# A change to a kernel

A Trainium2 kernel in raw Bass. Each change is traced through the code before it is run; then its result is given, and at the end why.

## The inputs

From the reference program:

~~~python
D_MODEL = 1024
BATCH = 1
SEQ = 256
DEPTH = 2
HEAD_DIM = 64
MIX_WIDTH = D_MODEL
DIFF_WIDTH = MIX_WIDTH // 2
MOBA_WIDTH = MIX_WIDTH - DIFF_WIDTH
DIFF_HEADS = DIFF_WIDTH // (2 * HEAD_DIM)
DIFF_V_DIM = 2 * HEAD_DIM
MOBA_HEADS = MOBA_WIDTH // HEAD_DIM
PROJ_WIDTH = 3 * DIFF_WIDTH + 3 * MOBA_WIDTH
N_BIAS_HEADS = DIFF_HEADS + MOBA_HEADS
D_FF = ((8 * D_MODEL // 3 + 127) // 128) * 128
CONV_WIDTH = 3
DIFF_Q_BLOCK = 128
MOBA_BLOCK = 256
MOBA_TOPK = 3
MOBA_Q_CHUNK = 64
REL_BUCKETS = 32
REL_MAX_EXACT = REL_BUCKETS // 2
REL_MAX_DISTANCE = 1024
NORM_EPS = 1e-6
GRID_W = 64
CTX_LEN = 256
CONV_W = 1024
CONV_K = 3
N_HEADS = 8
N_KV_HEADS = 2
HEAD_DIM_2 = 128
GROUP = N_HEADS // N_KV_HEADS
Q_BLOCK = 128
ROPE_THETA = 10000.0
ROPE_AXIS_DIM = HEAD_DIM_2 // 2
ROPE_PAIRS = ROPE_AXIS_DIM // 2
ATTN_SCALE = HEAD_DIM_2 ** -0.5
GLA_HEADS = 4
GLA_DK = D_MODEL // 2
GLA_DV = D_MODEL
GLA_DKH = GLA_DK // GLA_HEADS
GLA_DVH = GLA_DV // GLA_HEADS
GLA_RANK = 16
def setup_inputs(seed=0):
    out = dict(first_inputs(seed))
    for name, value in second_inputs(seed + 1).items():
        if name != "x":
            out[name + "_2"] = value
    return out
def setup_inputs(seed=0):
    import zlib
    import numpy as np
    out = dict(_drawn_inputs(seed))
    spreads = {}
    factors = {'qk_norm_g': 3.873,
     'diff_subln_g': 4.694,
     'ln_ffn_g': 3.244,
     'conv_b': 3.219,
     'g_post_2': 16.659,
     'q_norm_g_2': 33.803,
     'k_norm_g_2': 30.843,
     'b_decay_fwd_2': 21.482,
     'b_decay_bwd_2': 8.0,
     'gla_norm_g_2': 32.101,
     'b_gate_2': 8.0}
    for name, (base, spread) in spreads.items():
        noise = np.random.default_rng([zlib.crc32(name.encode()), seed]).standard_normal(out[name].shape)
        drawn = base * np.exp(spread * noise) if base else spread * noise
        out[name] = __import__('jax').numpy.asarray(drawn.astype(out[name].dtype))
    for name, factor in factors.items():
        out[name] = (out[name] * factor).astype(out[name].dtype)
    return out
~~~

## The kernel

This version passes the check below. Parts that the changes do not touch are left out, as marked.

~~~python
import concourse.bass as bass
from concourse import mybir
import math
from itertools import chain
import numpy as np
F32 = mybir.dt.float32
F32R = mybir.dt.float32r
U8 = mybir.dt.uint8
I32 = mybir.dt.int32
ALU = mybir.AluOpType
ACT = mybir.ActivationFunctionType
AX = mybir.AxisListType
ADD, SUB, MUL, MAX, MIN = ALU.add, ALU.subtract, ALU.mult, ALU.max, ALU.min
EPS = 1e-6
BUCKET_STARTS = list(range(17)) + [21, 27, 35, 46, 59, 77, 99, 128, 166, 216]
FF_TILES = 22
PCOLS = {}
_at = 0
for _name, _n in (("ln_attn", 16), ("ln_ffn", 16), ("qkg", 8), ("subg", 2), ("cw", 2 * 3 * 44), ("cb", 88),
                  ("c", 16), ("b_ada", 48), ("g_pre", 16), ("g_post", 16), ("cw2", 48), ("glag", 4),
                  ("b_gate", 48), ("b_dec", 16)):
# ... lines 22 to 25 left out
LEVELS = (64, 32, 16, 8, 4, 2, 1)
SPANS = 8
ASC = 128 ** -0.5
# ... lines 29 to 36 stand in the diff
BESIDE = (11, 12, 14, 15, 17, 18, 20, 21, 22, 23)
EARLY_Y = 22
BEHIND = ((0, 0), (0, 1, 0), (0, 0), (0, 2, 0, 0), (3,), (), (), ())
LEAD = ((5, 3), (1, 1))
# ... lines 41 to 43 left out
PF = 2
# ... lines 45 to 53 left out
        self.eng, self.met, self.last = eng, {}, None
        self.counts = isinstance(eng, Counter)
    def tick(self, signal, *names):
        signal.n += signal.step
        for name in names:
            signal.at[name] = signal.n
        self.last = (signal, signal.n)
        return signal.sem, signal.step
    def free(self, bank, name):
        self.last = (bank, bank.at[name])
        return bank.sem, 1
    def wait_ge(self, signal, name):
        value = name if isinstance(name, int) else signal.at.get(name, 1) if self.counts else signal.at[name]
        if self.met.get(id(signal), 0) < value:
            self.met[id(signal)] = value
            self.eng.wait_ge(signal.sem, value)
# ... lines 70 to 76 left out
    for _ in g:
# ... lines 78 to 98 left out
def gla_full(s, l):
    return s == 0 or l == 0
class Schedule:
    def __init__(self, order):
        self.order, self.used, self.steps, self.use = order, [], [], {}
        self.free, self.let_at, self.uses = [True] * 8, [0] * 8, [[] for _ in range(8)]
# ... lines 105 to 109 left out
    def add(self, *step):
        self.steps.append(step)
    def take(self, ring, name):
        b = min((b for b in ring if self.free[b]), key=lambda b: self.let_at[b])
        self.free[b] = False
        self.use[name] = (b, len(self.uses[b]) + 1, self.uses[b][-1] if self.uses[b] else None)
        self.uses[b].append(name)
        return name
    def give(self, name):
        b = self.use[name][0]
        assert self.uses[b][-1] == name
        self.free[b] = True
        self.let_at[b] = max(self.let_at) + 1
# ... lines 123 to 164 left out
    def group_n(self, key, name, g, tiles, ring, src, by_tile=False, ahead=PF, cut=False, made=()):
        for t in tiles:
            self.take(ring, key + (t,))
        if by_tile:
            us = [self.get_w(name, g * 4 + u) for u in range(4)]
            for t in tiles:
                at = 0
                if cut and t == tiles[-1]:
                    at = 2
                    self.add("gn_tile", key, t, us[:at], src, True, 0)
                    for u in us[:at]:
                        self.put_w(u)
                    yield None
                self.add("gn_tile", key, t, us[at:], src, t == tiles[-1], at)
                if t == tiles[-1]:
                    for u in us[at:]:
                        self.put_w(u)
                    if ahead:
                        self.split_upto(self.gets - 1 + ahead)
                yield t
            return
        for i in range(4):
            u = self.next_made(made) if made else self.get_w(name, g * 4 + i)
            self.add("gn", key, i, u, tiles, src)
            self.put_w(u)
            yield
    def norm(self, tag, ring, side=(), ahead=0):
        side = iter(side)
        self.add("stats", tag)
        for _ in range(ahead):
            next(side, None)
        for _ in self.products(tag, ring):
            next(side, None)
        drain(side)
    def norm_late(self, tag, ring, side=(), ahead=0):
        side = iter(side)
        for _ in range(ahead):
            next(side, None)
        for _ in self.products(tag, ring):
# ... lines 204 to 211 left out
        for _ in range(5):
            next(group)
        self.load_upto(self.gets + NR - 1)
        for kt, _ in enumerate(self.products(tag, [b for b in LOW7 if b not in ada_ring])):
# ... lines 216 to 228 left out
        for n, _ in enumerate(self.fill(1)):
# ... lines 230 to 241 left out
    def products(self, tag, ring, first=None):
# ... lines 243 to 265 left out
        for _ in range(groups):
# ... lines 267 to 270 left out
    def ada_ve(self, ring):
        def end(g):
# ... lines 273 to 354 left out
    def begin(self):
        ring = (2, 3, 4, 5, 6)
# ... lines 357 to 387 left out
    def block1(self, l):
# ... lines 389 to 395 left out
        for n, _ in enumerate(rows):
# ... lines 397 to 430 left out
        for j in range(FF_TILES + 2):
# ... lines 432 to 450 left out
            if j == 2 and l == 1:
                self.add("stats", "c0")
                context = self.products("c0", LO4)
            if 5 <= j < 13 and l == 1:
                next(context)
# ... lines 456 to 465 left out
    def gla_queries(self, l, src):
        for ft in range(4):
            u = self.get_w(f"wgq{l}", ft)
            n = self.take(LOW6 if l else ALL8, ("gq", l, ft))
            self.add("gq", l, ft, u, src)
# ... lines 471 to 536 stand in the diff
                u = self.get_w(f"wa{l}", {"b": 0, "c": 8, "x": 16, "z": 24}[nm] + ft)
                n = self.take(ring, ("ba", l, ft, nm))
                self.add("ba_mm", l, ft, nm, u, 0)
# ... lines 540 to 579 left out
    def heads_last(self, H):
# ... lines 581 to 599 left out
        for i, which in enumerate(("kv", "q0", "q1")):
# ... lines 601 to 603 left out
            if i < 2:
                weave(self.group_n(("q", l, i), f"wq{l}", i, (0, 1), HI4 if i else (2, 3), H), norms)
                drain(turns(which, LO4))
# ... lines 607 to 630 left out
        for step, ft in todo:
# ... lines 632 to 657 left out
        for ft in range(8):
# ... lines 659 to 681 left out
    def block2(self, l):
        last = l == 1
        tlist = (0, 1) if last else (0, 1, 2, 3)
        H = ("x1", "c1") if last else ("x0", "c0")
# ... lines 686 to 689 left out
        if not last:
            self.limit = self.gets + EARLY - 1
            for ft in range(EARLY):
                self.take((0, 1, 2, 3), ("gk", l, ft))
# ... lines 694 to 699 left out
        self.add("mark", f"proj{l}")
        for ft, u in enumerate(early):
# ... lines 702 to 704 left out
            self.add("gk", l, ft)
            self.give(("gk", l, ft))
        u = self.get_w(f"wr{l}", 0)
        n = self.take(ALL8, ("wr", l))
# ... lines 709 to 726 stand in the diff
                self.add("gv", l, g, t)
                self.give(("gv", l, g, t))
        self.add("mark", f"br{l}")
        weave(self.branch_a(l, LO4), scan, RA[l])
        self.add("mark", f"kv{l}")
        weave(self.group_n(("kv", l), f"wkv{l}", 0, (0, 1, 2, 3), HI4, H), self.conv_split(l), 2)
        self.add("mark", f"out{l}")
        self.add("gate_bias", l)
        if last:
            self.heads_last(H)
        else:
            self.heads_first(H, tlist)
        self.gate_z(l, "b", LO4)
        if not last:
            self.add("mark", "tables")
            self.add("tables", 1)
        more = iter(()) if last else self.ada_ve(HI4)
        weave(self.branch_out(l, 1, LO4), more, 1, 17)
        self.gate_z(l, "c", LO4)
# ... lines 746 to 760 left out
        for g in range(2):
            ring = ALL8 if last else (LO4, HI4)[g]
# ... lines 763 to 784 left out
        for kt, _ in enumerate(self.products("x1", LOW6)):
# ... lines 786 to 809 left out
class Common:
    def __init__(self, sb, banks, args, out, sched, signals, reads):
        self.sb, self.banks, self.args, self.out, self.sched = sb, banks, args, out, sched
        self.signals, self.reads, self.marks = signals, reads, {}
    def P(self, name):
        return self.banks[self.sched.use[name][0]]
    def read(self, name):
        return self.reads[self.sched.use[name][0]], name
    def par(self, name, i=0, n=1):
        c = PCOLS[name] + i
        return self.sb["PAR"][:, c:c + n]
# ... lines 821 to 832 left out
    def mark(self, name, engine, lane):
# ... lines 834 to 868 left out
def tensor_program(pe, k):
    T, sb, sched, s = pe.eng, k.sb, k.sched, k.signals
    mm = s["mm"]
# ... lines 872 to 874 left out
        before = sched.use[name][2]
# ... lines 876 to 883 left out
    def rows(src, kt):
# ... lines 885 to 888 left out
        if src[0] == "AB":
            _, l, w = src
# ... lines 891 to 928 left out
        P = bank(key + (t,))
# ... lines 930 to 936 left out
        P = bank(name)
        for _ in range(n):
            T.matmul(P[:, 0:128], IDENT, IDENT, start=True, stop=True)
    def warm_one(name, n):
        P = bank(name)
        pe.wait_ge(s["const_dve"], "one")
        for _ in range(n):
            T.matmul(P[:, :], V(sb["ONE"][:, 0:1], [0, 128]), V(sb["ONE"][:, 0:1], [0, 512]), start=True, stop=True)
    def prod(tag, kt):
        name = ("prod", tag, kt)
        P = bank(name)
        _, DG, _ = norm_tiles(sb, tag)
# ... lines 949 to 962 left out
    def ada_mm(g, i, u):
        raw, _, _, _ = k.slot(u)
        P = bank(("ada", g))
# ... lines 966 to 974 left out
        P = k.P(("ada", g))
# ... lines 976 to 982 left out
        P = bank(("adv", g, st))
# ... lines 984 to 988 left out
        P = bank(("bias",))
# ... lines 990 to 994 left out
        P = bank(name)
# ... lines 996 to 1003 left out
        st, fam = u % 8, u // 8
        half, ft = st % 2, st // 2
        P = bank(("sc", l, u))
# ... lines 1007 to 1015 left out
        P = bank(("tr", l, u))
# ... lines 1017 to 1024 left out
        P = bank(("pv", l, u // 4))
# ... lines 1026 to 1036 left out
        P = bank(("yT", l, k2))
# ... lines 1038 to 1044 left out
        P = bank(("up", l, j))
# ... lines 1046 to 1048 left out
    def down(l, j, u):
# ... lines 1050 to 1053 left out
        for t in range(2):
            for g in range(2):
# ... lines 1056 to 1058 left out
                end = j == FF_TILES - 1
# ... lines 1060 to 1064 left out
    def rank(l, u, src):
        P = bank(("wr", l))
# ... lines 1067 to 1076 left out
        P = k.P(("gk", l, ft))
# ... lines 1078 to 1083 left out
    def gq(l, ft, u, src):
        n = 256 if l else 512
        P = bank(("gq", l, ft))
        m = turned(P[:, 0:n], *halves(u), src, 0, n)
        m.then_inc(*pe.tick(mm, ("w", u), ("gq", l, ft)))
    def gdec(l, st, i):
        P = bank(("gd", l, st, i))
        d, hp = i // 2, i % 2
# ... lines 1092 to 1094 left out
        for hh in range(2):
# ... lines 1096 to 1099 left out
    def gprod(l, st, j):
# ... lines 1101 to 1103 left out
        for hp in range(2):
# ... lines 1105 to 1126 left out
    def gke(l, i):
        d, hp = i // 2, i % 2
        M = sb["GW"][:, KB if d else KF, :].rearrange("p (h n) -> p h n", h=4)
        P = bank(("ke", l, i))
        pe.wait_ge(s["gla_act"], ("K", l, 1))
        pe.wait_ge(s["gla_dve"], ("WK", l, 1, SPANS))
        for hh in range(2):
# ... lines 1134 to 1136 left out
    def gst(l, i):
        hp = i % 2
        P = bank(("st", l, i))
# ... lines 1140 to 1143 left out
        for hh in range(2):
# ... lines 1145 to 1149 left out
    def gout(l, st, h):
        P = bank(("go", l, st, h))
        for hp in range(2):
# ... lines 1153 to 1168 left out
    def ba_mm(l, ft, nm, u, part):
        NT = 256 if l else 512
        P = bank(("ba", l, ft, nm))
# ... lines 1172 to 1177 left out
        P = bank(("hT", l, which, h))
# ... lines 1179 to 1183 left out
    def gate(l, bi, ft, u):
        NT = 256 if l else 512
        P = bank(("mg", l, bi, ft))
        m = turned(P[:, 0:NT], *halves(u), ("x1", "c1") if l else ("x0", "c0"), 0, NT)
        m.then_inc(*pe.tick(mm, ("w", u), ("mg", l, bi, ft)))
    def branch(l, bi, ft, u):
        NT = 256 if l else 512
        P = bank(("br", l, bi, ft))
# ... lines 1192 to 1194 left out
        st, h, t = jobs2(l)[j]
        nk, k0 = (512, 0) if st == 0 else (256, 256)
        c = st * 256 + t * 128
        P = bank(("s2", l, j))
# ... lines 1199 to 1204 left out
        P = bank(("t2", l, j))
# ... lines 1206 to 1210 left out
        st, h, t = jobs2(l)[j]
        nk, k0 = (2, 2) if st else (4, 0)
        P = bank(("o2", l, j // 2))
# ... lines 1214 to 1220 left out
    def z(l, w, ft, u):
        NT = 256 if l else 512
        P = bank(("z", l, w, ft))
# ... lines 1224 to 1227 left out
        P = bank(("og", l, ft))
# ... lines 1229 to 1234 left out
        P = bank(("gr", l, st, hf))
# ... lines 1236 to 1254 left out
    return next((p for p in reversed(turned[:turned.index(u)]) if prob_slot(p) == prob_slot(u)), None)
# ... lines 1256 to 1294 left out
def scalar_program(act, k):
    A, sb, sched, s, par = act.eng, k.sb, k.sched, k.signals, k.par
    mm = s["mm"]
# ... lines 1298 to 1314 left out
    def split(u):
        raw, hi, _, _ = k.slot(u)
        before = sched.slot_before[u]
# ... lines 1318 to 1334 left out
    def stats(tag):
        junk, _, i = norm_tiles(sb, tag)
# ... lines 1337 to 1347 left out
    def prod(tag, kt):
        name = ("prod", tag, kt)
        P = k.P(name)
        if tag[0] in "af":
            act.wait_ge(mm, name)
            A.activation(HH[:, kt, 0:256], P[:, 0:256], ACT.Copy,
                         scale=par("ln_attn" if tag[0] == "a" else "ln_ffn", int(tag[1]) * 8 + kt)).then_inc(
                *act.tick(s["norm_act"], ("h", tag, kt)))
            return
        l, st = int(tag[1]), int(tag[0] == "c")
# ... lines 1358 to 1402 left out
        before = prob_slot_before(u)
# ... lines 1404 to 1424 left out
    def up(l, j):
        P, C, i = k.P(("up", l, j)), sb["FC"], j % 2
        for side in range(2):
# ... lines 1428 to 1435 left out
            A.activation(C[:, i, side, :], P[:, side * 256:side * 256 + 256], ACT.Identity,
                         scale=par("cw", (l * 3 + 2) * 44 + ft), bias=par("cb", l * 44 + ft)).then_inc(
                *act.tick(s["ffn_act"], ("c", l, j, side)))
        act.wait_ge(s["ffn_dve"], ("cv", l, j))
        A.activation(sb["FT"][:, i, :], C[:, i, 0, :], ACT.Tanh, scale=0.5).then_inc(
# ... lines 1441 to 1465 left out
    def spill2():
# ... lines 1467 to 1469 left out
        for st in range(2):
            A.dma_start(xscr(st), sb["XS"][:, 2 * st:2 * st + 2, :]).then_inc(*act.tick(s[f"spill{st}"]))
    def wdec(l):
# ... lines 1473 to 1477 left out
        A.dma_start(sb["WRAW"][:, :], k.args["wdec"][l, :, :]).then_inc(*act.tick(s["wdec"], ("l", l)))
    def rank(l, u, src):
        k.past(act, f"proj{l}")
        act.wait_ge(s["wdec"], ("l", l))
# ... lines 1482 to 1486 left out
    def gk(l, ft):
        act.wait_ge(mm, ("gk", l, ft))
        k.past(act, f"proj{l}")
        A.activation(sb["GK"][:, ft, :], k.P(("gk", l, ft))[:, :], ACT.Copy, scale=1.0).then_inc(
            *act.free(*k.read(("gk", l, ft))))
    def gq(l, ft, u, src):
        n = 256 if l else 512
        act.wait_ge(mm, ("gq", l, ft))
# ... lines 1495 to 1501 left out
        A.activation(sb["GQ"][:, ft, 0:n], k.P(("gq", l, ft))[:, 0:n], ACT.Copy, scale=ASC).then_inc(
            *act.free(*k.read(("gq", l, ft))))
    def gv(l, g, t):
        act.wait_ge(mm, ("gv", l, g, t))
        k.past(act, f"proj{l}")
        A.activation(sb["GV"][:, t, g * 512:(g + 1) * 512], k.P(("gv", l, g, t))[:, :], ACT.Copy,
                     scale=1.0).then_inc(*act.free(*k.read(("gv", l, g, t))))
    def gdec2(l, st):
        for d in range(2):
            e = sb["E4"][:, 2 * d:2 * d + 2, :].rearrange("p a n -> p (a n)")
            act.wait_ge(s["gla_dve"], ("z", l, st, d))
            A.activation(e, e, ACT.Exp, scale=-1.0).then_inc(*act.tick(s["gla_act"], ("ex", l, st, d)))
    def gln(l, st):
        for d in range(2):
            e = sb["E4"][:, 2 * d:2 * d + 2, :].rearrange("p a n -> p (a n)")
            act.wait_ge(s["gla_act"], ("ex", l, st, d))
# ... lines 1518 to 1523 stand in the diff
            A.activation(et, et, ACT.Exp, scale=1.0 / 16).then_inc(*act.tick(s["gla_act"], ("et", l, st, d)))
    def ginit(l, st):
# ... lines 1526 to 1531 stand in the diff
            A.activation(sb["GW"][:, kind, :].rearrange("p (h n) -> p h n", h=4),
                         sb["GK"][:, :, st * 256:(st + 1) * 256], ACT.Copy, scale=1.0).then_inc(
                *act.tick(s["gla_act"], *([("K", l, st)] if kind == KB else [])))
    def gwiden(l, st, j):
        if not gla_full(st, l) or j >= SPANS - 2:
            return
        act.wait_ge(s["gla_dve"], ("WK", l, st, j + 1))
        if j:
            act.wait_ge(mm, ("gp", l, st, j, 1))
        h = 2 ** (j + 1)
        A.activation(sb["KC"][:, :, :], V(sb["GW"][:, KF, 0:1], [2 * h, 512 // h], [(KB - KF) * 1024 + h, 2], [1, h]),
                     ACT.Copy, scale=1.0).then_inc(*act.tick(s["gla_act"], ("C", l, st, j + 1)))
    def keep(l, st, j):
        if j < SPANS - 1:
            return
        for hp in range(2):
            name = ("gp", l, st, j, hp)
            act.wait_ge(mm, name)
            k.past(act, f"gla{l}{st}")
            A.activation(sb["ATX"][:, hp * 4:hp * 4 + 4, :], k.P(name)[:, :].rearrange("p (a n) -> p a n", a=4),
                         ACT.Copy, scale=1.0).then_inc(*act.free(*k.read(name)))
    def gke(l, i):
        act.wait_ge(mm, ("ke", l, i))
        if gla_full(1, l):
            act.wait_ge(mm, ("gp", l, 1, SPANS - 1, 1))
        else:
            act.wait_ge(s["gla_dve"], ("la", l, 1, 1))
        A.activation(sb["KE"][:, i, :, :].rearrange("p a n -> p (a n)"), k.P(("ke", l, i))[:, :], ACT.Copy,
                     scale=1.0).then_inc(*act.free(*k.read(("ke", l, i))))
    def gst2(l, i):
        d, hp = i // 2, i % 2
        act.wait_ge(mm, ("st", l, i))
        k.past(act, f"gla{l}1")
        A.activation(sb["ST"][:, d, hp * 2:hp * 2 + 2, :].rearrange("p a n -> p (a n)"), k.P(("st", l, i))[:, :],
                     ACT.Copy, scale=1.0).then_inc(*act.free(*k.read(("st", l, i))))
    def gout2(l, st, h):
        act.wait_ge(mm, ("go", l, st, h))
        A.activation(V(sb["GV"][:, st * 2, h * 256:h * 256 + 1], [1024, 2], [1, 256]),
                     k.P(("go", l, st, h))[:, :].rearrange("p (t n) -> p t n", t=2), ACT.Copy, scale=1.0).then_inc(
            *act.free(*k.read(("go", l, st, h))))
    def gsq(l, st):
        k.past(act, f"gla{l}{st}")
        for t in range(2):
            for h in range(4):
                act.wait_ge(*k.read(("go", l, st, h)))
                act.wait_ge(*act.last)
                A.activation(sb["SQ2"][:, :], sb["GV"][:, st * 2 + t, h * 256:(h + 1) * 256], ACT.Square, scale=1.0,
                             accum_out=sb["GSS"][:, 0, t * 4 + h:t * 4 + h + 1]).then_inc(
                    *act.tick(s["gla_act"], ("gs", l, st, t * 4 + h)))
    def branch_tiles(l, ft):
        NT = 256 if l else 512
# ... lines 1583 to 1588 left out
    def ba_c(l, ft):
        c, _, _, NT = branch_tiles(l, ft)
# ... lines 1591 to 1594 left out
    def ba_x(l, ft):
        _, u, cv, _ = branch_tiles(l, ft)
        act.wait_ge(*k.read(("ba", l, ft, "x")))
        tile_before(l, ft)
        A.activation(cv, u, ACT.Copy, scale=par("cw2", (l * 3 + 1) * 8 + ft)).then_inc(
            *act.tick(s["branch_act"], ("cv", l, ft)))
    def ba_z(l, ft):
        c, _, _, NT = branch_tiles(l, ft)
# ... lines 1603 to 1606 left out
    def split_a(l, kt):
        NT = 256 if l else 512
# ... lines 1609 to 1614 left out
        P = k.P(name)
# ... lines 1616 to 1633 left out
    def gate(l, bi, ft, u):
        NT = 256 if l else 512
# ... lines 1636 to 1668 left out
        st, h, t = jobs2(l)[j]
# ... lines 1670 to 1674 left out
    def z(l, w, ft, u):
        NT = 256 if l else 512
# ... lines 1677 to 1684 left out
    def split_z(l, w, ft):
        NT = 256 if l else 512
        if w == "b":
            act.wait_ge(s["branch_dve"], ("zv", l, ft))
        else:
            act.wait_ge(*k.read(("og", l, ft)))
# ... lines 1691 to 1698 left out
    def split_s(l, kt):
        NT = 256 if l else 512
# ... lines 1701 to 1711 left out
        x_square(l, 0, t)
    def x_out(l, t):
        x_square(l, 1, t)
# ... lines 1715 to 1721 stand in the diff
            "split_z": split_z, "gate_row": gate_row, "split_s": split_s, "x_half": x_half, "x_out": x_out}
    for step, *a in sched.steps:
        if step == "mark":
            k.mark(a[0], "act", act)
# ... lines 1726 to 1731 left out
def vector_program(dve, k):
    W, sb, sched, s, par = dve.eng, k.sb, k.sched, k.signals, k.par
    mm = s["mm"]
# ... lines 1735 to 1753 left out
        W.scalar_tensor_tensor(out=t, in0=t, scalar=-10 / 3, in1=t, op0=ADD, op1=MUL).then_inc(*dve.tick(signal))
        dve.wait_ge(*dve.last)
        W.scalar_tensor_tensor(out=y, in0=t, scalar=5.0, in1=y, op0=ADD, op1=MUL).then_inc(*dve.tick(signal))
# ... lines 1757 to 1759 left out
        W.scalar_tensor_tensor(out=t, in0=t, scalar=-0.5 * c ** 2, in1=x, op0=MUL, op1=MUL).then_inc(
            *dve.tick(signal))
        dve.wait_ge(*dve.last)
        W.scalar_tensor_tensor(out=dst, in0=t, scalar=1.5, in1=y, op0=ADD, op1=MUL).then_inc(
            *dve.tick(signal, name))
# ... lines 1765 to 1768 left out
        W.scalar_tensor_tensor(out=CS[:, 1, :], in0=CS[:, 0, :], scalar=1.0, in1=par("c", 0, 16), op0=ADD,
                               op1=MUL).then_inc(*dve.tick(s["const_dve"]))
# ... lines 1771 to 1776 left out
    def picks():
        c, I = s["const_dve"], sb["IDENT"]
        W.memset(sb["CSP"][:, :, :], 0.0).then_inc(*dve.tick(c))
        dve.wait_ge(s["par"], 32)
# ... lines 1781 to 1785 left out
    def lam(l):
# ... lines 1787 to 1803 left out
        W.tensor_scalar(sm[:, 6:7], par("qkg", l * 4), 0.125, None, MUL).then_inc(*dve.tick(c))
        W.tensor_scalar(sm[:, 7:8], par("qkg", l * 4 + 2), 0.125, None, MUL).then_inc(*dve.tick(c))
        W.tensor_scalar(sm[:, 8:9], par("subg", l), 1.0 - lam_init, None, MUL).then_inc(*dve.tick(c, ("cols", l)))
# ... lines 1807 to 1810 left out
        before = sched.slot_before[u]
# ... lines 1812 to 1819 left out
    def ada_turn(g):
        P = k.P(("ada", g))
        dve.wait_ge(mm, ("ada", g))
        W.tensor_tensor(MT[:, 0, 4 * g:4 * g + 4, :], P[:, 256:264].rearrange("p (j s) -> p j s", j=4),
                        V(par("b_ada", 4 * g, 4), [1, 4], [0, 2]), ADD).then_inc(*dve.free(*k.read(("ada", g))))
        if g == 3:
            for i in range(4):
                dve.wait_ge(*k.read(("ada", i)))
            W.scalar_tensor_tensor(out=sb["GP"][:, 0, :, :], in0=MT[:, 0, 8:16, :], scalar=1.0,
                                   in1=V(par("g_pre", 0, 8), [1, 8], [0, 2]), op0=ADD, op1=MUL).then_inc(
# ... lines 1830 to 1855 left out
        W.tensor_reduce(out=V(MT[:, 1, 4 * g:4 * g + 1, st], [2, 4]),
                        in_=k.P(name)[:, :].rearrange("p (a n) -> p a n", a=4), axis=AX.X, op=ADD,
                        negate=None).then_inc(*dve.free(*k.read(name)))
    def adv_fin():
# ... lines 1860 to 1862 left out
        W.tensor_tensor(MT[:, 1, :, :], MT[:, 1, :, :], V(par("b_ada", 24, 24), [1, 24], [0, 2]), ADD).then_inc(
            *dve.tick(s["const_dve"]))
        dve.wait_ge(*dve.last)
        W.scalar_tensor_tensor(out=sb["GP"][:, 1, :, :], in0=MT[:, 1, 8:16, :], scalar=1.0,
                               in1=V(par("g_pre", 8, 8), [1, 8], [0, 2]), op0=ADD, op1=MUL).then_inc(
# ... lines 1868 to 1875 left out
        W.scalar_tensor_tensor(out=junk[:, i, :], in0=x, scalar=1.0, in1=x, op0=MUL, op1=MUL,
                               accum_out=sb["SS"][:, t:t + 1]).then_inc(*dve.tick(n, ("sq", tag)))
# ... lines 1878 to 1894 left out
        P = k.P(name)
# ... lines 1896 to 1902 left out
        l, st = int(tag[1]), int(tag[0] == "c")
# ... lines 1904 to 1946 left out
    def scores(l, u):
        LG, fam, st = sb["E3"][:, u % 4, :], u // 8, u % 8
# ... lines 1949 to 1959 left out
        for i, c, strip in ((0, slice(0, 128), slice(128, 256)), (1, slice(128, 384), slice(0, 256))):
            W.tensor_tensor_reduce(out=LG[:, c], in0=k.P(name)[:, c], in1=sb["BIAS"][:, hb, strip], scale=-1.0,
                                   scalar=3.0e38, op0=ADD, op1=MIN, accum_out=R[:, 0, 2 * u + i:2 * u + i + 1]).then_inc(
# ... lines 1963 to 1976 left out
        W.scalar_tensor_tensor(out=R[:, 3, o:o + 2], in0=R[:, 2, o:o + 2], scalar=sb["SM"][:, 5:6],
                               in1=R[:, 1, o - 2:o], op0=MUL, op1=MUL).then_inc(*dve.tick(v))
# ... lines 1979 to 1997 left out
        W.tensor_reduce(out=sb["QSY"][:, 0, 0:4], in_=sb["SQY"][:, :].rearrange("p (g d) -> p g d", d=128), axis=AX.X,
                        op=ADD, negate=None).then_inc(*dve.tick(v, ("ys", l, g)))
# ... lines 2000 to 2016 left out
        W.scalar_tensor_tensor(out=ol, in0=k.P(name)[:, :].rearrange("p (f n) -> p f n", f=2),
                               scalar=sb["SM"][:, 8:9] if k2 < 2 else 1.0, in1=oh.bitcast(F32), op0=MUL,
                               op1=SUB).then_inc(*dve.free(*k.read(name)))
# ... lines 2020 to 2024 left out
    def up(l, j):
        P, C, i, f = k.P(("up", l, j)), sb["FC"], j % 2, s["ffn_dve"]
# ... lines 2027 to 2039 left out
        W.scalar_tensor_tensor(out=th, in0=th, scalar=1.0, in1=C[:, i, 0, :], op0=ADD, op1=MUL).then_inc(
# ... lines 2041 to 2043 left out
        W.scalar_tensor_tensor(out=th, in0=th, scalar=0.5, in1=C[:, i, 1, :], op0=MUL, op1=MUL).then_inc(
# ... lines 2045 to 2063 left out
    def rank(l, u, src):
        g, c = s["gla_dve"], slice(64, 96)
# ... lines 2066 to 2068 left out
        c, P = slice(32, 64), k.P(("wr", l))
        dve.wait_ge(s["gla_act"], ("rh", l))
        W.tensor_tensor(sb["RT"][c, :], P[c, :], sb["RT"][c, :].bitcast(F32), SUB).then_inc(
            *dve.free(*k.read(("wr", l))))
# ... lines 2073 to 2089 stand in the diff
            for i in (2 * d, 2 * d + 1):
                dve.wait_ge(*k.read(("gd", l, st, i)))
            W.scalar_tensor_tensor(out=et, in0=et, scalar=-LOWEST,
                                   in1=sb["E4"][:, 2 * d:2 * d + 2, :].rearrange("p a n -> p (a n)"), op0=ADD,
                                   op1=SUB).then_inc(*dve.tick(s["gla_dve"], ("la", l, st, d)))
    def ginit(l, st):
        GW, ET, g = sb["GW"], sb["ET"], s["gla_dve"]
# ... lines 2097 to 2102 stand in the diff
        for ft in range(4):
            dve.wait_ge(*k.read(("gq", l, ft)))
        for d, kind in ((0, QF), (1, QB)):
            W.tensor_tensor(GW[:, kind, :].rearrange("p (h n) -> p h n", h=4), q,
                            ET[:, d, :].rearrange("p (h n) -> p h n", h=4), MUL).then_inc(
                *dve.tick(g, *([("W", l, st, 0)] if d else [])))
    def gwiden(l, st, j):
        GW, ET, g, h = sb["GW"], sb["ET"], s["gla_dve"], 2 ** j
        n, full = 512 // h, gla_full(st, l)
        low, high = V(ET[:, 0, 0:1], [1024, 2], [2, n]), V(ET[:, 0, 0:1], [1024, 2], [2, n], off=1)
        dve.wait_ge(s["gla_act"], ("C", l, st, j) if full and 0 < j < SPANS - 1 else ("K", l, st))
        dve.wait_ge(*dve.last)
        if full and j == SPANS - 1:
            dve.wait_ge(mm, ("gp", l, st, j, 1))
        if st or j < SPANS - 1:
            a = V(GW[:, KF, 0:1], [(KB - KF) * 1024 + h, 2], [2 * h, n], [1, h])
            W.tensor_tensor(a, a, V(ET[:, 0, 0:1], [1023, 2], [2, n], [0, h], off=1), MUL).then_inc(
                *dve.tick(g, ("WK", l, st, j + 1)))
        if full and (not st or j < SPANS - 1):
            dve.wait_ge(mm, ("gp", l, st, j, 1))
            for d, kind, at in ((0, QF, h), (1, QB, 0)):
                a = V(GW[:, kind, 0:1], [2 * h, n], [1, h], off=at)
                W.tensor_tensor(a, a, V(ET[:, d, 0:1], [2, n], [0, h], off=d), MUL).then_inc(
                    *dve.tick(g, *([("W", l, st, j + 1)] if d else [])))
        if j < SPANS - 1:
            dve.wait_ge(*dve.last)
            W.tensor_tensor(V(ET[:, 0, 0:1], [1024, 2], [1, n]), low, high, MUL).then_inc(*dve.tick(g))
    def keep(l, st, j):
        if j == SPANS - 1:
            return
        for hp in range(2):
            name = ("gp", l, st, j, hp)
            P4 = k.P(name)[:, :].rearrange("p (a n) -> p a n", a=4)
            o = sb["ATT"][:, hp * 4:hp * 4 + 4, :]
            dve.wait_ge(mm, name)
            if j < 0:
                k.past(dve, f"gla{l}{st}")
                W.scalar_tensor_tensor(out=o, in0=P4, scalar=2.0, in1=V(sb["IDENT"][:, 0:1], [0, 4], [1, 128]),
                                       op0=MUL, op1=MUL).then_inc(*dve.free(*k.read(name)))
            else:
                m = LEVELS.index(2 ** j)
                dve.wait_ge(*k.read(("gp", l, st, j - 1, hp)))
                dve.wait_ge(s["const_dve"], "mask")
                W.copy_predicated(o, V(sb["MASK"][:, m * 128:m * 128 + 1], [0, 4], [1, 128]), P4).then_inc(
                    *dve.free(*k.read(name)))
    def gnorm(l, st):
        GSS = sb["GSS"]
        for i in range(8):
            dve.wait_ge(s["gla_act"], ("gs", l, st, i))
        rsqrt(s["gla_dve"], ("gr", l, st), GSS[:, 1, 0:8], GSS[:, 0, 0:8], 1.0 / 256, 8)
    def branch_tiles(l, ft):
        NT = 256 if l else 512
        return [sb["WA1" if l else "WA"][:, ft % 2, i, 0:NT] for i in range(3)] + [NT]
    def ba_x(l, ft):
        c, u, cv, NT = branch_tiles(l, ft)
# ... lines 2158 to 2166 left out
        w = [par("cw2", (l * 3 + q) * 8 + ft) for q in range(3)]
        dve.wait_ge(s["branch_act"], ("cv", l, ft))
        for st in range(1 if l else 2):
# ... lines 2170 to 2176 left out
    def ba_b(l, ft):
        _, _, cv, NT = branch_tiles(l, ft)
# ... lines 2179 to 2181 left out
        W.scalar_tensor_tensor(out=cv, in0=k.P(name)[:, 0:NT], scalar=0.5, in1=cv, op0=MUL, op1=MUL).then_inc(
            *dve.free(*k.read(name)))
    def ba_z(l, ft):
        c, _, cv, NT = branch_tiles(l, ft)
        name = ("ba", l, ft, "z")
        dve.wait_ge(s["branch_act"], ("tz", l, ft))
        W.scalar_tensor_tensor(out=c, in0=c, scalar=1.0, in1=k.P(name)[:, 0:NT], op0=ADD, op1=MUL).then_inc(
            *dve.free(*k.read(name)))
# ... lines 2190 to 2193 left out
    def split_low(l, w, kt, v):
        NT = 256 if l else 512
# ... lines 2196 to 2241 left out
    def gate_bias(l):
        k.past(dve, f"out{l}")
        W.tensor_scalar(sb["BG"][:, 0:24], par("b_gate", l * 24, 24), 0.5, None, MUL).then_inc(
            *dve.tick(s["branch_dve"], ("bg", l)))
    def branch(l, bi, ft, u):
        NT = 256 if l else 512
# ... lines 2248 to 2269 left out
    def z(l, w, ft, u):
        NT = 256 if l else 512
# ... lines 2272 to 2275 left out
    def zb(l, ft):
        NT = 256 if l else 512
# ... lines 2278 to 2283 left out
    def zc(l, ft):
        NT = 256 if l else 512
# ... lines 2286 to 2289 left out
        dve.wait_ge(mm, ("og", l, ft))
        W.scalar_tensor_tensor(out=v, in0=k.P(("og", l, ft))[:, 0:NT], scalar=par("glag", l * 2 + ft % 2), in1=v,
                               op0=MUL, op1=MUL).then_inc(*dve.free(*k.read(("og", l, ft))))
# ... lines 2293 to 2295 left out
    def gate_col(l):
# ... lines 2297 to 2300 left out
        for st in range(1 if l else 2):
            W.tensor_tensor(sb["GC"][:, st, :], MT[:, l, 16:24, st], par("g_post", l * 8, 8), MUL).then_inc(
                *dve.tick(s["branch_dve"], ("gc", l, st)))
    def gate_diag(l, st, hf):
        dve.wait_ge(s["branch_dve"], ("gc", l, st))
        if st or hf:
            dve.wait_ge(mm, ("gr", l, st if hf else st - 1, 1 - hf))
        for j in range(4):
            W.tensor_scalar(sb["DG"][:, j, :], IDENT, sb["GC"][:, st, hf * 4 + j:hf * 4 + j + 1], 16.0, MUL,
                            MUL).then_inc(*dve.tick(s["branch_dve"], ("gd", l, st, hf, j)))
    def split_s(l, kt):
        NT = 256 if l else 512
# ... lines 2313 to 2354 left out
def pool_program(pool, k):
# ... lines 2356 to 2410 left out
    def gnorm(l, st):
        pool.wait_ge(s["gla_dve"], ("gr", l, st))
# ... lines 2413 to 2416 left out
    def split_low(l, w, kt, v):
        NT = 256 if l else 512
# ... lines 2419 to 2428 left out
    def branch(l, bi, ft, u):
        if bi == 0:
            return
        NT = 256 if l else 512
# ... lines 2433 to 2488 left out
def build(nc, args, out):
# ... lines 2490 to 2493 left out
        def put(self, name, off, shape, dt=F32):
            n = int(np.prod(shape[1:])) * (1 if dt == U8 else 4)
            h = nc.alloc_sbuf_tensor_at(name, shape, dt, offset=base + off)
            self.t[name] = h
            return -(-(off + n) // 32) * 32
# ... lines 2499 to 2520 left out
    o = m.put("ROPE", o, [128, 2, 2, 2, 128])
    o = m.put("GN", o, [128, 2, 128])
    C = o
    q = m.put("XS", C, [128, 4, 1024])
    m.put("QT", C, [128, 8, 512])
    m.put("ARAW", C, [128, 3, 1024])
    m.put("E4", C + 8192, [128, 4, 512])
    m.put("GW", C, [128, 4, 1024])
    m.put("KE", C + 4096, [128, 4, 4, 128])
    m.put("KT", q, [128, 2, 512])
    m.put("ACC", q, [128, 2, 2, 512])
    m.put("VV", q + 4096, [128, 4, 256])
    m.put("ET", q, [128, 2, 1024])
# ... lines 2534 to 2603 left out
    signals = {n: Signal(nc.alloc_semaphore(n)) for n in SIGNALS}
    signals.update({n: Signal(nc.alloc_semaphore(n), 16) for n in DMAS})
# ... lines 2606 to 2614 left out
    with nc.Block() as block:
        @block.sync
        def _(eng):
            sync_program(Lane(eng), k)
        @block.scalar
        def _(eng):
            scalar_program(Lane(eng), k)
        @block.vector
        def _(eng):
            vector_program(Lane(eng), k)
        @block.gpsimd
        def _(eng):
            pool_program(Lane(eng), k)
        @block.tensor
        def _(eng):
# ... lines 2630 to 2652 left out
def lay_out(inp):
# ... lines 2654 to 2681 left out
    wdec = np.zeros((2, 4, 32, 1024), np.float32)
# ... lines 2683 to 2713 left out
~~~

## The check

Each version is built for the chip and then run in the instruction-level simulator with its race detector on. The run must end, and the outputs must be finite and agree with the reference within bounds. A version can fail by a data race, a semaphore race, a deadlock, NaN or inf, wrong values, a read of memory that it has not written, or a refusal by the build. The simulator fills memory that was never written with NaN and refuses most reads of bytes that still belong to an earlier tile. The race detector takes semaphore waits and drains, with what follows from them, as order. Queue order serves between TensorE's matmuls and transposes, except in the row-tile case below; on another engine it does not order a compute instruction's write after an earlier compute instruction's read, whatever the distance. It also counts as data races, when nothing orders them, two engines on one PSUM bank and 32-partition quadrant, reads included; two matmuls from different row tiles of one tiling mode into one bank and quadrant; and two Pool instructions in which different Q7 cores both read or both write the same 16 partitions, the cores being counted from each operand's start partition. A wait on an engine's compute instruction covers its earlier compute instructions. Most reads of SBUF or PSUM bytes last written under another tensor's name are refused, padding included.

## Change 1, to the kernel above

~~~diff
--- before.py
+++ after.py
@@ -29,8 +29,9 @@
 NR, NS = 5, 4
 LO4, HI4, LOW6, LOW7, ALL8 = (0, 1, 2, 3), (4, 5, 6, 7), (0, 1, 2, 3, 4, 5), (0, 1, 2, 3, 4, 5, 6), (0, 1, 2, 3, 4, 5, 6, 7)
 RA = [2.0, 1.25]
-IC, PC = (4, 5), (8, 17)
-KEYS = ((0,) * 8, (2, 1, 1, 2, 2, 2, 2, 1))
+IC, PC = (4, 6), (3, 1)
+GAPS = ((1, 2), (2, 3))
+KEYS = ((0, 0, 0, 0, 1, 1, 1, 2), (1, 2, 2, 2, 2, 3, 1, 2))
 LOWEST = -30.0
 EARLY = 3
 FIRST = 11
@@ -471,66 +472,90 @@
             self.put_w(u)
             self.give(n)
             yield
+    def decays(self, l, s, ring):
+        self.add("mark", f"gla{l}{s}")
+        for i in range(4):
+            self.take(ring, ("gd", l, s, i))
+            self.add("gdec", l, s, i)
+        yield
+        self.add("gdec2", l, s)
+        yield GAPS[l][0]
+        self.add("gln", l, s)
+        for i in range(4):
+            self.give(("gd", l, s, i))
+        yield GAPS[l][1]
+        self.add("gexp", l, s)
+        yield
+    def doubling(self, l, s, ring):
+        full = gla_full(s, l)
+        if full:
+            for hp in range(2):
+                self.take(ring, ("gp", l, s, -1, hp))
+            self.add("gprod", l, s, -1)
+            yield LEAD[l][s]
+        for j in range(SPANS + full):
+            if full and j < SPANS:
+                for hp in range(2):
+                    self.take(ring, ("gp", l, s, j, hp))
+            if full:
+                self.add("keep", l, s, j - 1)
+                for hp in range(2):
+                    self.give(("gp", l, s, j - 1, hp))
+            if j < SPANS:
+                if full:
+                    self.add("gprod", l, s, j)
+                self.add("gwiden", l, s, j)
+            yield IC[l] if full else 1
+    def keys_turned(self, l, ring):
+        for i in range(4):
+            n = self.take(ring, ("ke", l, i))
+            self.add("gke", l, i)
+            self.give(n)
+            if i % 2:
+                yield
+    def states(self, l, ring):
+        for i in range(5):
+            if i < 4:
+                self.take(ring, ("st", l, i))
+                self.add("gst", l, i)
+            if i:
+                self.add("gst2", l, i - 1)
+                self.give(("st", l, i - 1))
+            yield
+    def outputs(self, l, s, ring):
+        for h in range(5):
+            if h < 4:
+                self.take(ring, ("go", l, s, h))
+                self.add("gout", l, s, h)
+            if h >= 1:
+                self.add("gout2", l, s, h - 1)
+                self.give(("go", l, s, h - 1))
+            yield
+    def rows_norm(self, l, s):
+        self.add("gsq", l, s)
+        yield
+        self.add("gnorm", l, s)
+        yield
     def gla(self, l, ring):
-        for s in (1, 0):
-            full = gla_full(s, l)
-            self.add("mark", f"gla{l}{s}")
-            for i in range(4):
-                self.take(ring, ("gd", l, s, i))
-                self.add("gdec", l, s, i)
-            yield
-            self.add("gdec2", l, s)
-            for i in range(4):
-                self.give(("gd", l, s, i))
-            yield
-            self.add("gln", l, s)
-            yield PC[l]
-            self.add("ginit", l, s)
-            if full:
-                for hp in range(2):
-                    self.take(ring, ("gp", l, s, -1, hp))
-                self.add("gprod", l, s, -1)
-            yield LEAD[l][s]
-            for j in range(SPANS + 1):
-                if full and j < SPANS:
-                    for hp in range(2):
-                        self.take(ring, ("gp", l, s, j, hp))
-                if full:
-                    self.add("keep", l, s, j - 1)
-                    for hp in range(2):
-                        self.give(("gp", l, s, j - 1, hp))
-                if j < SPANS:
-                    if full:
-                        self.add("gprod", l, s, j)
-                    self.add("gwiden", l, s, j)
-                yield IC[l] if full else 1
-            if s == 1:
-                for i in range(7):
-                    if i < 4:
-                        n = self.take(ring, ("ke", l, i))
-                        self.add("gke", l, i)
-                        self.give(n)
-                    if 1 <= i < 5:
-                        self.take(ring, ("st", l, i - 1))
-                        self.add("gst", l, i - 1)
-                    if 2 <= i < 6:
-                        self.add("gst2", l, i - 2)
-                        self.give(("st", l, i - 2))
-                    yield
-            if not full:
-                continue
-            for h in range(5):
-                if h < 4:
-                    self.take(ring, ("go", l, s, h))
-                    self.add("gout", l, s, h)
-                if h >= 1:
-                    self.add("gout2", l, s, h - 1)
-                    self.give(("go", l, s, h - 1))
-                yield
-            self.add("gsq", l, s)
-            yield
-            self.add("gnorm", l, s)
-            yield
+        yield from self.decays(l, 1, ring if l else LO4)
+        self.add("ginit", l, 1)
+        yield
+        yield from self.doubling(l, 1, ring)
+        yield from self.keys_turned(l, ring)
+        if gla_full(1, l):
+            yield from self.states(l, ring)
+            yield from self.outputs(l, 1, ring)
+        yield from self.decays(l, 0, ring)
+        if not gla_full(1, l):
+            yield from self.states(l, ring)
+        yield PC[l]
+        self.add("ginit", l, 0)
+        yield
+        if gla_full(1, l):
+            yield from self.rows_norm(l, 1)
+        yield from self.doubling(l, 0, ring)
+        yield from self.outputs(l, 0, ring)
+        yield from self.rows_norm(l, 0)
     def branch_a(self, l, ring):
         for ft in range(8):
             for i, nm in enumerate("cxbz"):
@@ -709,18 +734,20 @@
         self.add("rank", l, u, H)
         self.put_w(u)
         self.give(n)
+        scan, steps = self.gla(l, HI4), iter(KEYS[l])
         for ft in range(len(early), 4):
             u = self.get_w(f"wgk{l}", ft)
-            n = self.take(ALL8, ("gk", l, ft))
+            n = self.take(LO4 if last else ALL8, ("gk", l, ft))
             self.add("gk_mm", l, ft, u, None)
             self.put_w(u)
             self.add("gk", l, ft)
             self.give(n)
+            if last:
+                next(scan)
         if not last:
             drain(self.gla_queries(0, H))
-        scan, steps = self.gla(l, HI4), iter(KEYS[l])
         for g in range(2):
-            for _ in self.group_n(("gv", l, g), f"wgv{l}", g, (0, 1, 2, 3), LO4 if last else ALL8, H):
+            for _ in self.group_n(("gv", l, g), f"wgv{l}", g, (0, 1, 2, 3), HI4 if g and not last else LO4, H):
                 for _ in range(next(steps)):
                     next(scan)
             for t in range(4):
@@ -1518,6 +1545,7 @@
             act.wait_ge(s["const_dve"], "one")
             A.activation(e, e, ACT.Ln, scale=1.0, bias=sb["ONE"][:, 0:1]).then_inc(
                 *act.tick(s["gla_act"], ("ln", l, st, d)))
+    def gexp(l, st):
         for d in range(2):
             et = sb["ET"][:, d, :]
             act.wait_ge(s["gla_dve"], ("la", l, st, d))
@@ -1526,6 +1554,8 @@
         k.past(act, f"gla{l}{st}", SCAN)
         spilled(act, k, l)
         act.wait_ge(s["gla_dve"], ("la", l, st, 1))
+        if st == 0:
+            act.wait_ge(mm, ("st", l, 3))
         for ft in range(4):
             act.wait_ge(*k.read(("gk", l, ft)))
         for kind in (KF, KB):
@@ -1715,7 +1745,7 @@
     does = {"start": start, "cs": cs, "lam": lam, "split": split, "ada_row": ada_row, "adv_load": adv_load, "stats": stats, "scale": scale,
             "prod": prod, "v_copy": v_copy, "qk_sums": qk_sums, "qk_turn": qk_turn, "scores": scores, "turn": turn1,
             "y": y, "y_turn": y_turn, "up": up, "tables": tables, "spill_ctx": spill_ctx, "spill_x": spill_x,
-            "spill2": spill2, "wdec": wdec, "rank": rank, "gk": gk, "gq": gq, "gv": gv, "gdec2": gdec2, "gln": gln,
+            "spill2": spill2, "wdec": wdec, "rank": rank, "gk": gk, "gq": gq, "gv": gv, "gdec2": gdec2, "gln": gln, "gexp": gexp,
             "ginit": ginit, "gwiden": gwiden,
             "keep": keep, "gke": gke, "gst2": gst2, "gout2": gout2, "gsq": gsq, "ba_c": ba_c, "ba_x": ba_x, "ba_z": ba_z, "split_a": split_a, "head_sum": head_sum,
             "head_turn": head_turn, "gate": gate, "scores2": scores2, "turn2": turn2, "values2": values2, "z": z,
@@ -2073,17 +2103,21 @@
     def gdec2(l, st):
         k.past(dve, f"gla{l}{st}", SCAN)
         spilled(dve, k, l)
-        for op, o in ((MAX, sb["E4"]), (MIN, sb["ET"][:, :, :].rearrange("p d (i n) -> p (d i) n", i=2))):
-            for i in range(4):
-                name = ("gd", l, st, i)
-                dve.wait_ge(mm, name)
-                for hh in range(2):
-                    c = slice(hh * 256, hh * 256 + 256)
-                    end = (dve.free(*k.read(name)) if op == MIN and hh else
-                           dve.tick(s["gla_dve"], *([("z", l, st, i // 2)] if op == MAX and hh and i % 2 else [])))
-                    W.tensor_scalar(o[:, i, c], k.P(name)[:, c], par("b_dec", l * 8 + i * 2 + hh), LOWEST, ADD,
-                                    op).then_inc(*end)
+        for i in range(4):
+            dve.wait_ge(mm, ("gd", l, st, i))
+            for hh in range(2):
+                c = slice(hh * 256, hh * 256 + 256)
+                W.tensor_scalar(sb["E4"][:, i, c], k.P(("gd", l, st, i))[:, c], par("b_dec", l * 8 + i * 2 + hh),
+                                LOWEST, ADD, MAX).then_inc(
+                    *dve.tick(s["gla_dve"], *([("z", l, st, i // 2)] if hh and i % 2 else [])))
     def gln(l, st):
+        for i in range(4):
+            name = ("gd", l, st, i)
+            for hh in range(2):
+                c = slice(hh * 256, hh * 256 + 256)
+                W.tensor_scalar(sb["ET"][:, i // 2, i % 2 * 512 + hh * 256:i % 2 * 512 + hh * 256 + 256],
+                                k.P(name)[:, c], par("b_dec", l * 8 + i * 2 + hh), LOWEST, ADD, MIN).then_inc(
+                    *(dve.free(*k.read(name)) if hh else dve.tick(s["gla_dve"])))
         for d in range(2):
             et = sb["ET"][:, d, :]
             dve.wait_ge(s["gla_act"], ("ln", l, st, d))
@@ -2097,6 +2131,8 @@
         for d in range(2):
             dve.wait_ge(s["gla_act"], ("et", l, st, d))
         dve.wait_ge(g, ("la", l, st, 1))
+        if st == 0:
+            dve.wait_ge(mm, ("st", l, 3))
         if not gla_full(st, l):
             return
         q = sb["GQ"][:, :, st * 256:(st + 1) * 256]
~~~

### Trace

1. The hunks, in order.
   - Constants: IC, PC and KEYS change, and GAPS is added.
   - `gla` is split into `decays`, `doubling`, `keys_turned`, `states`, `outputs` and `rows_norm`. It touches banks gd, gp, ke, st, go and buffers E4, ET, GW, KE.
   - block2: the scan is created earlier, layer 1 steps it during the gk loop, and the gv rings change to LO4/HI4.
   - Scalar: `gexp` is cut out of `gln`, `ginit` for st 0 waits on `("st", l, 3)`, and the dispatch table gains `gexp`.
   - Vector: the MIN pass moves from `gdec2` to `gln`, with the bank frees, and `ginit` gains the same st wait.

2. Scan order per layer. `gla_full(s, l)` is `s == 0 or l == 0`.
   - Layer 0: decays 1, ginit 1, doubling 1, keys_turned, states, outputs 1, decays 0, ginit 0, rows_norm 1, doubling 0, outputs 0, rows_norm 0.
   - Layer 1: decays 1, ginit 1, doubling 1 (not full), keys_turned, decays 0, states, ginit 0, doubling 0, outputs 0, rows_norm 0.
   - In layer 1, then, `gdec2(1, 0)` is now scheduled before every `gst(1, i)`. Before the change all gst steps preceded mark `gla10`.

3. Step counts. Does the layer 0 scan find free banks?
   - `KEYS[0]` is 0,0,0,0,1,1,1,2, so five scan steps run during gv group 1: gdec, gdec2, gln, gexp, ginit.
   - gv group 0 had LO4 and gave it back, group 1 holds HI4, and decays 1 takes LO4. The first HI4 take is in `doubling`, after gv is given. `take` always finds a bank here.
   - Layer 1: `early` appears to be empty when last (its definition is left out), so four `next(scan)` calls run gdec, gdec2, gln, gexp.
   - `KEYS[1]` sums to 15, giving 19 steps. Step 5 is ginit, 6 to 13 doubling, 14 and 15 keys, 16 gdec(1,0), 17 gdec2, 18 gln, 19 gexp.
   - States start in the weave with branch_a. HI4 is free of gv, which uses LO4 because last is true. No deadlock over banks appears.

4. The MIN move. The new target is `ET[:, i // 2, i % 2 * 512 + hh * 256 ...]`.
   - For i = 0, 1, 2, 3 the flat starts are 0, 512, 1024, 1536, the same floats as the old `(d i)` view. The operands are PSUM in and fp32 SBUF out, which is legal.
   - The `("z", l, st, d)` tick still falls on hh 1 of odd i.
   - `gln` frees each bank on hh 1, and the schedule gives gd after gln, so the two agree.
   - The later combine waits `k.read(("gd", l, st, i))` and `("ln", l, st, d)`. Nothing is read before it is written.

5. `gexp` reads ET after `wait_ge(s["gla_dve"], ("la", l, st, d))` and ticks `("et", ...)`, which DVE ginit awaits. DVE has no `gexp` and needs none. This closes.

6. Layout of the region at C, in bytes.
   - GW `[128, 4, 1024]`: C to C+16384, 4096 per kind.
   - E4 at C+8192, `[128, 4, 512]`: C+8192 to C+16384, 2048 per i.
   - KE at C+4096, `[128, 4, 4, 128]`: C+4096 to C+12288, 2048 per i.
   - ET at q = C+16384, clear of KE.
   - So KE i = 2 is C+8192 to C+10240, exactly E4 i = 0. KE i = 3 is exactly E4 i = 1.

7. Is KE still needed when E4 is written in layer 1?
   - `gke` on ScalarE fills `sb["KE"][:, i, :, :]` for i = 0..3 at steps 14 and 15.
   - `gdec2(1, 0)` at step 17 writes `sb["E4"][:, i, c]` for i = 0..3, gated by `k.past(dve, "gla10", SCAN)` and `("gd", 1, 0, i)`.
   - The mark gla10 sits after keys_turned and before states. It can cover the gke copies but not gst.
   - The Exp and Ln on ScalarE then rewrite E4 in place.
   - The operand lines of `gst` (1140 to 1149) are left out, but no printed line reads KE, it is indexed by the same i, and `gst` is the state product taken after it. The added `act.wait_ge(mm, ("st", l, 3))` before ginit overwrites GW also treats gst as the last reader of that region.
   - Hence gst(1, 2) and gst(1, 3) want keys that E4 has replaced.

8. Could PE run gst before the E4 writes, leaving a race instead?
   - decays 0 takes all four HI4 banks for gd and gives them at gln. Each `("st", 1, i)` therefore lands on a bank whose previous user is a gd tile, and `bank` looks up that `before` user.
   - The gd read is the DVE MIN on hh 1, queued after every E4 MAX. A wait on it covers those earlier DVE writes.
   - The ScalarE Ln is not covered by that MIN. But states for hp 1 need GV columns 512 to 1023, copied by ScalarE `gv(1, 1, t)`, and those steps are added after step 19, behind the Ln of step 18. A PE wait for GV then covers the Ln. That wait is on an unprinted line.
   - On the visible order, gst(1, 2) comes after the E4 writes on every schedule: it reads bytes last written under the name E4.

9. Layer 0, same question. States and outputs 1 finish before mark gla00, so E4 of decays 0 follows gst through `k.past`. ginit 0 also waits `("st", 0, 3)`. This closes, given that SCAN (definition not shown) includes PE.

10. GSS in layer 0. rows_norm 1 now follows mark gla00.
    - Does `gsq(0, 0)` overwrite `GSS[:, 0]` while DVE gnorm 1 reads it? DVE gnorm 1 precedes the DVE `keep` steps of doubling 0. These feed gout on PE, and gsq waits `k.read(("go", 0, 0, h))`. That chain orders it.
    - The Pool gnorm 1 read of `GSS[:, 1]` against the later DVE rsqrt write is no longer covered by the gla00 mark. Other Pool-to-PE or Pool-to-DVE waits are in left-out lines. This remains a possible race, undecided.

11. Weighing. The overlap of KE i = 2, 3 with E4 i = 0, 1 is certain from the printed offsets, and in layer 1 the overwrite is scheduled before the use. The first refusal is expected at gst(1, 2), a read of KE bytes that now belong to E4. If an order in step 8 were missing, the same spot would show as a data race. The GSS question in step 10 is only possible. The forecast is a failure by a read of another tensor's data.

Verdict before the run: it reads memory that it has not written, or goes out of bounds (chance of passing: 7 in 100).

### Result

The version failed with a data race.

~~~text
RaceCondition: Single-core race (core 0)
WRITE(GSS_63) without proper synchronization with prior op READ(GSS_63) which is Pool instruction #74, but this WRITE is only synchronized with Pool instructions through #73.
Prior Instruction I-10556 :  PL TensorTensor wait:S[gla_dve]>=71 out=[dt.float32@GV_84_set+2048:[[4096, 128], [1, 1024]]] in=[dt.float32@GV_84_set+2048:[[4096, 128], [1, 1024]], dt.float32@GSS_63_set+16:[[32, 128], [1, 4], [0, 256]]] op=AluOpType.mult  update:S[gla_pool]++1
Current Instruction I-7675 : DVE TensorScalarPtr wait:S[gla_dve]>=109 out=[dt.float32@GSS_63_set+16:[[32, 128], [1, 8]]] in=[dt.float32@RS_61_set+64:[[96, 128], [1, 8]], 1.5, dt.float32@RS_61_set+32:[[96, 128], [1, 8]]] op0=AluOpType.add reverse0=False op1=AluOpType.mult reverse1=False apply_transpose=False is_tensor_scalar_addr=False is_scalar_tensor_tensor=True is_tensor_tensor_scan=False negate_second_output=False  update:S[gla_dve]++1
~~~

## Trying a fix

Step 10's undecided race: DVE I-7675 writes `GSS[:, 1]`, covered through Pool #73, while Pool #74 (I-10556) reads it for GV tile 2, stream 1. DVE must wait for Pool. Steps 6 to 8 also stand: E4 overwrites KE, so E4 takes the outer GW kinds.

~~~diff
--- before.py
+++ after.py
@@ -1536,10 +1536,10 @@
     def gdec2(l, st):
         for d in range(2):
-            e = sb["E4"][:, 2 * d:2 * d + 2, :].rearrange("p a n -> p (a n)")
+            e = sb["E4"][:, 6 * d:6 * d + 2, :].rearrange("p a n -> p (a n)")
             act.wait_ge(s["gla_dve"], ("z", l, st, d))
             A.activation(e, e, ACT.Exp, scale=-1.0).then_inc(*act.tick(s["gla_act"], ("ex", l, st, d)))
     def gln(l, st):
         for d in range(2):
-            e = sb["E4"][:, 2 * d:2 * d + 2, :].rearrange("p a n -> p (a n)")
+            e = sb["E4"][:, 6 * d:6 * d + 2, :].rearrange("p a n -> p (a n)")
             act.wait_ge(s["gla_act"], ("ex", l, st, d))
             act.wait_ge(s["const_dve"], "one")
@@ -2108,5 +2108,5 @@
             for hh in range(2):
                 c = slice(hh * 256, hh * 256 + 256)
-                W.tensor_scalar(sb["E4"][:, i, c], k.P(("gd", l, st, i))[:, c], par("b_dec", l * 8 + i * 2 + hh),
+                W.tensor_scalar(sb["E4"][:, i + i // 2 * 4, c], k.P(("gd", l, st, i))[:, c], par("b_dec", l * 8 + i * 2 + hh),
                                 LOWEST, ADD, MAX).then_inc(
                     *dve.tick(s["gla_dve"], *([("z", l, st, i // 2)] if hh and i % 2 else [])))
@@ -2125,5 +2125,5 @@
                 dve.wait_ge(*k.read(("gd", l, st, i)))
             W.scalar_tensor_tensor(out=et, in0=et, scalar=-LOWEST,
-                                   in1=sb["E4"][:, 2 * d:2 * d + 2, :].rearrange("p a n -> p (a n)"), op0=ADD,
+                                   in1=sb["E4"][:, 6 * d:6 * d + 2, :].rearrange("p a n -> p (a n)"), op0=ADD,
                                    op1=SUB).then_inc(*dve.tick(s["gla_dve"], ("la", l, st, d)))
     def ginit(l, st):
@@ -2184,4 +2184,6 @@
     def gnorm(l, st):
         GSS = sb["GSS"]
+        if st == 0 and gla_full(1, l):
+            dve.wait_ge(s["gla_pool"], ("rows", l, 1))
         for i in range(8):
             dve.wait_ge(s["gla_act"], ("gs", l, st, i))
@@ -2463,4 +2465,9 @@
         if low_by_pool(l, w, ft):
             split_low(l, w, ft, sb["ZB"][:, 1, 0:256 if l else 512])
+    gnorm_rows = gnorm
+    def gnorm(l, st):
+        gnorm_rows(l, st)
+        signal, n = pool.last
+        signal.at[("rows", l, st)] = n
     def branch(l, bi, ft, u):
         if bi == 0:
@@ -2561,5 +2568,5 @@
     m.put("QT", C, [128, 8, 512])
     m.put("ARAW", C, [128, 3, 1024])
-    m.put("E4", C + 8192, [128, 4, 512])
+    m.put("E4", C, [128, 8, 512])
     m.put("GW", C, [128, 4, 1024])
     m.put("KE", C + 4096, [128, 4, 4, 128])
~~~

The wait covers Pool's last normalisation of stream 1, which needs nothing from the later DVE step, so no cycle arises. E4 now uses bytes C to C+4096 and C+12288 to C+16384, clear of KE, within GW's extent and at unchanged schedule. The risks are left-out uses of E4, what `SCAN` and `spilled` cover for the first kind, and how the counting pass keeps names. A pass is more likely than not. Chance of passing: 72 in 100.

The patched version passed the check.

The run confirms that both edits together pass; it was not run on a chip. The DVE wait cures the reported race without undoing the split of `gla`, and gives up only the freedom of DVE `gnorm(0, 0)` to precede Pool's work. That `pool.last` marks Pool's last row-scaling instruction rests on left-out lines. "E4 overwrites KE" follows from the offsets and step order, but that `gst` still needs those bytes rests on left-out lines, and no run reported it or tested the E4 move alone.

## Why change 1 failed

The deciding rule is that a buffer's rewrite on one engine needs an order, through semaphore waits or drains, after another engine's earlier reads of it. It comes from the message and from the Trainium skill's architecture page, which calls unsynchronised concurrent access to the same memory a real hazard. Before change 1, `gnorm` for s = 1 preceded mark `gla00`, so `k.past` likely covered that Pool work. A chip could scale rows with the wrong factors (not run).

The trace in hindsight. Step 10 found the right pair and said the mark no longer covers it, but left it "undecided". Step 11 then ranked it as "only possible" below a layer 1 fault, though layer 0 comes first, so its forecast of a first refusal at `gst(1, 2)`, and the verdict built on it, were wrong.

The printed code offered a test: across engines, DVE `gnorm` waits only on `("gs", l, st, i)`, and `gsq(0, 0)` waits only on the mark `gla00`, which now precedes Pool's `gnorm(0, 1)`, on `("go", 0, 0, h)` and on ScalarE's own instructions. Pool's s = 1 result goes to GV tiles 2 and 3, which `gout2` for st 0 does not touch. No printed link therefore leads back through Pool.

The overlap in steps 6 to 8 is counted correctly. It was not reported, and the layer 1 order makes it a likely second fault (not run alone). In the printed lines the patched version lacks it: of `m.put("E4", C, [128, 8, 512])` only indices 0, 1, 6 and 7 are used, and these lie either side of KE.

To carry over. When a step is moved past a mark that used to order it, list every buffer the step shares with later steps and find, for each engine that reads or writes it, an order through waits or drains that replaces the mark. Rank open faults by when they run, so an undecided race in an earlier layer is settled before a certain fault in a later one.
